# A change to a kernel

A Trainium2 kernel in raw Bass. Each change is traced through the code before it is run; then its result is given, and at the end why.

## The inputs

From the reference program:

~~~python
D_MODEL = 1024
BATCH = 1
SEQ = 512
DEPTH = 2
DEC_BATCH = 8
DEC_SEQ = 8
PAST_LEN = 2048
PAGE_SIZE = 128
N_A = DEPTH // 2
N_B = DEPTH - N_A
MEM_W = D_MODEL // 4
H_MEM = 4
MEM_HD = MEM_W // H_MEM
N_MEM = 256
RET_HD = 128
H_RET = (D_MODEL - MEM_W) // RET_HD
RET_W = H_RET * RET_HD
RET_CHUNK = 128
V_HD = 128
H_MLA = (D_MODEL - MEM_W) // V_HD
MLA_W = H_MLA * V_HD
Q_LORA = 384
KV_LORA = 256
NOPE = 128
ROPE = 64
Q_BLOCK = 128
D_FF = 4 * D_MODEL
ROPE_BASE = 10000.0
EPS = 1e-6
kernel_name = 'yoco_retention_mla_memory_decoder_step'
F32 = jnp.float32
~~~

The reference program's inputs, by name, type and shape:

~~~text
x_prompt: float32 [1, 512, 1024]
x_sample: float32 [8, 8, 1024]
mem_prompt: float32 [1, 256, 1024]
state_ret: float32 [1, 8, 6, 128, 128]
cache_mla: float32 [160, 128, 320]
cache_mem_k: float32 [2, 8, 256, 4, 64]
cache_mem_v: float32 [2, 8, 256, 4, 64]
page_table: int32 [8, 16]
a_norm1: float32 [1, 1024]
a_w_in: float32 [1, 1024, 3328]
a_w_out: float32 [1, 1024, 1024]
b_norm1: float32 [1, 1024]
b_w_in: float32 [1, 1024, 640]
b_q_norm: float32 [1, 384]
b_w_qb: float32 [1, 384, 1152]
b_w_out: float32 [1, 1024, 1024]
kv_norm: float32 [1024]
w_dkv: float32 [1024, 320]
kv_a_norm: float32 [256]
w_uk: float32 [6, 256, 128]
w_uv: float32 [6, 256, 128]
mem_norm: float32 [2, 1024]
w_mem_k: float32 [2, 1024, 256]
w_mem_v: float32 [2, 1024, 256]
mlp_norm: float32 [2, 1024]
w_up: float32 [2, 1024, 4096]
w_down: float32 [2, 4096, 1024]
final_norm: float32 [1024]
~~~

## The kernel

This version passes the check below. Parts that the changes do not touch are left out, as marked.

~~~python
from contextlib import ExitStack
import numpy as np
import concourse.bass as bass
from concourse import mybir
F32 = mybir.dt.float32
F32R = mybir.dt.float32r
I32 = mybir.dt.int32
ALU = mybir.AluOpType
ACT = mybir.ActivationFunctionType
AX = mybir.AxisListType.X
P = 128
D = 1024
KD = D // P
SEQ, NB, TS = 512, 8, 8
NS = NB * TS
ROWS = SEQ + NS
# ... lines 17 to 21 left out
H_MLA, Q_LORA, KV, NOPE, ROPE = 6, 384, 256, 128, 64
CKR = KV + ROPE
# ... lines 24 to 31 left out
TURNS = RT + 1 + H_MLA
MEM_UNITS = 2 * RT
UNITS = MEM_UNITS + RT * H_MLA
CHUNKS = 16
PAIRS = NB // 2
ITEMS = H_MLA + 2 * RT
HT = H_MLA * TS
SLOT = [0] + [(1, 2, 3, 0, 4)[(n - 1) % 5] for n in range(1, CHUNKS)]
GROUP = 8
NGROUP = D_FF // (GROUP * P)
NEW = NS
CHUNK = 512
# ... lines 44 to 67 left out
A_XH = A_RES + ACTS
# ... lines 69 to 74 left out
A_KT = A_WL + NSPLIT * KD * P * 4
A_MROW = A_KT + DEPTH * 2 * NMEM * 4
A_IDENT = A_MROW + DEPTH * 2 * 512 * 4
# ... lines 78 to 80 left out
A_RSTD = A_VEC + 256
A_SS = A_RSTD + TILE
# ... lines 83 to 117 left out
def build(nc, t, o):
    with ExitStack() as ctx:
        def sb(name, shape, dtype, where):
            size = int(np.prod(shape[1:])) * 4
# ... lines 122 to 135 left out
        ident = sb("ident", [P, P], F32, A_IDENT)
# ... lines 137 to 190 left out
        qr = takeB("qr", [P, H_MLA // 2, ROWS])
# ... lines 192 to 197 left out
        qs = takeB("qs", [P, 6, NB, HT])
        ropeCb = sb("ropeCb", [P, ROWS], F32, qs0 + 1024)
        ropeSb = sb("ropeSb", [P, ROWS], F32, qs0 + 1024 + TILE)
        rqs = sb("rqs", [P, NS], F32, A_SS + 4096)
# ... lines 202 to 229 left out
        CH = 8 * CKR * 4
        page_at = [(w, w + CH // 2) for w in (A_XL + 3 * TILE, A_RAW, A_RAW + CH, A_RAW + 2 * CH)] + [(crow_at, A_RSTD + 8192)]
        pages = [[sb(f"pages{n}_{bb}", [P, 4, CKR], F32, page_at[n][bb]) for bb in range(2)] for n in range(5)]
        cTs = [sb(f"cTs{n}", [P, 20, P], F32, A_XH + n * CH) for n in range(2)]
        mE = sb("mE", [P, 2, CHUNK], F32, A_XH + 2 * CH)
        mPT = sb("mPT", [P, 2, CHUNK], F32, A_RSTD)
        sE = sb("sE", [P, 2, CHUNK], F32, A_RSTD + 4096)
# ... lines 237 to 240 left out
        sO = sb("sO", [P, KV], F32, A_KT + 1024)
# ... lines 242 to 244 left out
        ps = ctx.enter_context(nc.psum_tensor("ps", [P, 8, 512], F32))
# ... lines 246 to 253 left out
        dve_own, act_own = sem("dve_own"), sem("act_own")
# ... lines 255 to 275 left out
        r_rows, r_act, r_dve, r_sc, r_masked, r_kv, r_st, r_up, r_state, r_o = (
            sem(f"r_{n}") for n in ("rows", "act", "dve", "sc", "masked", "kv", "st", "up", "state", "o"))
        r_var, r_std, r_norm, r_back, r_mix, r_hi, r_lo = (
            sem(f"r_{n}") for n in ("var", "std", "norm", "back", "mix", "hi", "lo"))
        b_in, uk_in, uk_tr, uk_T = sem("b_in"), sem("uk_in"), sem("uk_tr"), sem("uk_T")
# ... lines 281 to 284 left out
        ab_ps, l_q = sem("ab_ps"), sem("l_q")
        u_half, u_sc, u_max, u_exp, u_norm, u_tr, u_pt, u_pv, u_hi, u_lo = (
            sem(f"u_{n}") for n in ("half", "sc", "max", "exp", "norm", "tr", "pt", "pv", "hi", "lo"))
        pg_in = [[sem(f"pg_in{n}_{bb}") for bb in range(2)] for n in range(5)]
        uv_in, uvs_in, table_in = sem("uv_in"), sem("uvs_in"), sem("table_in")
        l_tr, l_keys_act, l_keys_dve, l_new, l_probs, l_back, l_sc, l_max, l_exp, l_alpha, l_pv, l_o, l_fin = (
            sem(f"l_{n}") for n in ("tr", "keys_act", "keys_dve", "new", "probs", "back", "sc", "max", "exp", "alpha", "pv", "o", "fin"))
# ... lines 292 to 296 left out
        def chunk_step(n):
            return 5 * (n // 4) + 1 + n % 4
        t_order = []
# ... lines 300 to 311 left out
        t_at = {what: x for x, what in enumerate(t_order)}
        def t_done(what):
            kind, n, u = what
            if kind == "keys":
                return (l_keys_dve, n + 1) if u == 3 else (l_keys_act, 4 * n + min(u, 3) + 1)
            return {"new": l_new, "probs": l_probs, "back": l_back}[kind], n + 1
# ... lines 318 to 322 left out
        def _(sp):
# ... lines 324 to 363 left out
            def load_pages(n):
                for bb in range(2):
                    for g in range(4):
                        e = (2 * (n // 4) + bb) * NPAGES + 4 * (n % 4) + g
                        page = sp.value_load(table[0:1, e:e + 1], min_val=0, max_val=t["cache_mla"].shape[0] - 1)
                        sp.dma_start(pages[SLOT[n]][bb][:, g, :],
                                     t["cache_mla"][bass.ds(page, 1), :, :].rearrange("a p n -> p (a n)")).then_inc(pg_in[SLOT[n]][bb], 16)
# ... lines 371 to 384 left out
            for n in range(1, CHUNKS):
                before = [x for x in range(n) if SLOT[x] == SLOT[n]]
                if before:
                    sp.wait_ge(l_pv, chunk_step(before[-1]) + 1)
# ... lines 389 to 392 left out
            sp.wait_ge(l_pv, chunk_step(12) + 1)
# ... lines 394 to 409 left out
        def _(pool):
# ... lines 411 to 416 left out
            def sample_memory(layer):
                m = mem[layer]
                def keys(b):
                    if b >= 4:
                        pool.wait_ge(ms_tr, NB * layer + b - 3)
                    pool.dma_start(m["kc"][:, b % 4], t["cache_mem_k"][layer, b].rearrange("(r p) h d -> p r (h d)", p=P)).then_inc(ms_kc[b % 4], 16)
# ... lines 423 to 469 left out
            pool.wait_ge(l_sc, chunk_step(14) + 1)
# ... lines 471 to 473 left out
        def _(pe):
            mm = pe.matmul
            def dense(m, hi, lo, n=HALF, i=None, ready=None, k=None, part=None, half=None, final=None):
# ... lines 477 to 495 left out
                if final in part:
                    last.then_inc(left_ready if half == 0 else acc_ready, 1)
# ... lines 498 to 520 left out
            def row_scales():
# ... lines 522 to 526 left out
                mm(ps[:, 7, 0:NS], ones[0:NS, :], t1[0:NS, SEQ:ROWS], start=True, stop=True).then_inc(ss_ps, 1)
# ... lines 528 to 549 left out
            def kv_to_rows(m):
# ... lines 551 to 553 left out
                else:
                    pe.wait_ge(ms_kT, NB)
# ... lines 556 to 581 left out
            def sample_keys(layer, b):
                kc = mem[layer]["kc"]
                pe.wait_ge(ms_kc[b % 4], 16 * (2 * layer + b // 4 + 1))
                if b >= 2:
                    pe.wait_ge(ms_kT, NB * layer + b - 1)
# ... lines 587 to 596 left out
            def sample_scores(layer, g):
                G, mb = 2 * layer + g, mem[layer]
                pe.wait_ge(ms_kT, NB * layer + 4 * g + 4)
# ... lines 600 to 629 left out
            def ret_rows(h):
# ... lines 631 to 640 left out
                mm(ps[0:NS, 6, 256:256 + NS], zk[:, SEQ:ROWS], zq[:, SEQ:ROWS], start=True, stop=True).then_inc(r_rows, 1)
# ... lines 642 to 647 left out
            def ret_kv(h):
# ... lines 649 to 653 left out
                for half in range(2):
                    rows = slice(32 * half, 32 * half + 32)
                    mm(ps[rows, 6, 0:P], aTs[:, rows], vrs[:, :], start=True, stop=False)
                for b in range(NB // 2):
                    for half in range(2):
                        rows = slice(32 * half, 32 * half + 32)
                        last = mm(ps[rows, 6, 0:P], qexp[:, 4 * half + b, :], s0[:, 4 * half + b, :], start=False, stop=(b == NB // 2 - 1))
                last.then_inc(r_kv, 1)
            def ret_update(h):
                pe.wait_ge(r_masked, h + 1)
                pe.wait_ge(r_st, h + 1)
                for half in range(2):
                    rows = slice(32 * half, 32 * half + 32)
# ... lines 667 to 675 left out
            def ret_back(h):
# ... lines 677 to 679 left out
                pe.transpose(ps[:, 6, 0:NS], onorm[0:NS, RT, :], ident[0:NS, 0:NS]).then_inc(r_back, 1)
# ... lines 681 to 829 left out
            mm(ps[:, 4, 0:NS], ones[:, :], ss[:, SEQ:ROWS], start=True, stop=True).then_inc(ss_ps, 1)
# ... lines 831 to 857 left out
            def turn(n):
                if n == 0:
                    pe.wait_ge(c_done, 1)
                    pe.wait_ge(ms_kT, 2 * NB)
                if n >= 2:
                    pe.wait_ge(*((c_row, n - 1) if n - 2 <= RT else (uk_T, n - 1 - (RT + 1))))
                bank = 4 + n % 2
                if n <= RT:
                    rows = P if n < RT else NS
                    for c in range(2):
                        pe.transpose(ps[0:rows, bank, P * c:P * c + P], cT[:, c, P * n:P * n + rows], ident[:, :])
                    pe.transpose(ps[0:rows, bank, 2 * P:2 * P + 64], krz[0:64, 0, P * n:P * n + rows], ident[0:64, 0:64]).then_inc(c_tr, 1)
                elif n < TURNS:
                    if n == RT + 1:
                        pe.wait_ge(uk_in, 32)
                    for c in range(2):
                        last = pe.transpose(ps[:, bank, P * c:P * c + P], uk[:, c, n - RT - 1, :], ident[:, :])
# ... lines 875 to 880 left out
            def key_or_value(e):
                if e >= 4:
                    pe.wait_ge((kv_act, kv_dve)[e % 2], (e - 4) // 2 + 1)
                for c in range(2):
                    if e < H_MLA:
                        last = mm(ps[:, e % 4, 0:SEQ], uk[:, c, e, :], cT[:, c, 0:SEQ], start=(c == 0), stop=(c == 1))
                    else:
                        r, half = (e - H_MLA) // 2, (e - H_MLA) % 2
# ... lines 889 to 898 stand in the diff
            pe.wait_ge(ms_lo, 4)
            for c in range(2):
# ... lines 901 to 906 stand in the diff
                if not 0 <= q < MEM_UNITS:
                    return
                if q >= 2:
                    pe.wait_ge(u_exp, q - 1)
                i, b = q // 2, q % 2
                mm(ps[:, q % 2, 0:256], qm[0:64, b, P * i:P * i + P], kT[0:64, 1, b, :], start=True, stop=True).then_inc(u_half, 1)
            def unit_scores(q):
# ... lines 914 to 921 left out
                else:
                    i, h = (q - MEM_UNITS) // H_MLA, (q - MEM_UNITS) % H_MLA
                    keys = P * (i + 1)
                    mm(ps[:, q % 2, 0:keys], qn[:, h, P * i:P * i + P], kn[:, h, 0:keys], start=True, stop=False)
                    last = mm(ps[:, q % 2, 0:keys], qr[:, h // 2, P * i:P * i + P], krz[:, h % 2, 0:keys], start=False, stop=True)
                last.then_inc(u_sc, 1)
            def unit_turn(q):
# ... lines 929 to 933 left out
                if q < MEM_UNITS:
                    for r in range(2):
                        for a in range(2):
                            last = pe.transpose(ps[:, 2, P * (2 * r + a):P * (2 * r + a) + P],
                                                mE[:, q % 2, 256 * a + P * r:256 * a + P * r + P], ident[:, :])
                else:
                    for j in range((q - MEM_UNITS) // H_MLA + 1):
                        last = pe.transpose(ps[:, 2, P * j:P * j + P], mE[:, q % 2, P * j:P * j + P], ident[:, :])
                last.then_inc(u_tr, 1)
            def unit_values(q):
# ... lines 944 to 951 left out
                            h = a + 2 * (q % 2)
                            last = mm(ps[64 * a:64 * a + 64, 3, 0:P], mrow[:, 1, r, MEM_W + 64 * h:MEM_W + 64 * h + 64],
                                      mPT[:, q % 2, 256 * r + P * a:256 * r + P * a + P], start=(r == 0), stop=(r == 1))
                else:
                    i, h = (q - MEM_UNITS) // H_MLA, (q - MEM_UNITS) % H_MLA
# ... lines 957 to 994 stand in the diff
                    for bb in range(2):
                        kk = cT[:, c, SEQ:ROWS] if c < 2 else krz[:, 0, SEQ:ROWS]
                        last = mm(ps[64 * bb:64 * bb + HT, 6, 0:NEW], qs[:, c, 2 * pair + bb, :], kk, start=(c == 0), stop=(c == 2))
                last.then_inc(l_sc, 1)
            def page_scores(n):
                if not 0 <= n < CHUNKS:
                    return
                s = chunk_step(n)
                pe.wait_ge(l_q, 2)
                pe.wait_ge(l_exp, s)
                pe.wait_ge(l_keys_act, 4 * n + 4)
                pe.wait_ge(l_keys_dve, n + 1)
                for odd in range(2):
                    for c in range(3):
                        for bb in range(2):
                            x = 10 * bb + 2 * (2 * odd + c)
                            last = mm(ps[64 * bb:64 * bb + HT, 6, :].rearrange("p (g o k) -> p o g k", g=2, o=2)[:, odd],
                                      qs[:, 3 * odd + c, 2 * (n // 4) + bb, :], cTs[n % 2][:, x:x + 2, :],
                                      start=(c == 0), stop=(c == 2))
                last.then_inc(l_sc, 1)
            def new_values(n):
                if not (0 <= n < CHUNKS and n % 4 == 0):
# ... lines 1017 to 1021 left out
                for bb in range(2):
                    last = mm(ps[64 * bb:64 * bb + 64, 7, 0:KV], sPT[0:NEW, s % 2, 0, 64 * bb:64 * bb + 64], crow[0:NS, RT, 0:KV],
                              start=True, stop=True)
                last.then_inc(l_pv, 1)
            def page_values(n):
                if not 0 <= n < CHUNKS:
                    return
                s = chunk_step(n)
                pe.wait_ge(l_probs, n + 1)
                pe.wait_ge(l_o, s)
                for g in range(4):
                    for bb in range(2):
# ... lines 1034 to 1051 stand in the diff
                new_values(n - 1)
                turned("keys", n, 4)
                unit_scores(2 * (n + 1))
                if n % 4 == 2 and n > 2:
                    turned("back", n // 4 - 1)
                unit_turn(2 * n)
                turned("probs", n - 1)
# ... lines 1059 to 1061 left out
            dense(M_OUT[1], tiles(mh), tiles(ml), half=0)
            turned("back", PAIRS - 1)
            dense(M_OUT[1] + 1, tiles(mh), tiles(ml), half=0)
            pe.wait_ge(uvs_in, 32)
            pe.wait_ge(l_back, PAIRS)
            pe.wait_ge(l_exp, 5 * PAIRS)
# ... lines 1068 to 1072 left out
            for first, stop in ((0, 2), (2, RT + 1)):
# ... lines 1074 to 1076 left out
                for r in range(first, stop):
                    rows = P if r < RT else NS
                    last = mm(ps[0:rows, 7, 64 * r:64 * r + 64], ss[:, P * r:P * r + rows], ones[:, 0:64], start=True, stop=True)
# ... lines 1080 to 1082 left out
                for n in range(2 * first, 2 * stop):
                    r, g = n // 2, n % 2
                    rows = P if r < RT else NS
                    if n >= 7:
                        pe.wait_ge((y_row_dve, y_row_act)[(n - 7) % 2], (n - 7) // 2 + 1)
                    for j in range(4):
                        last = pe.transpose(ps[0:rows, (n + 4) % 7, P * j:P * j + P], ytmp[:, 4 * g + j, P * r:P * r + rows], ident[:, :])
                    last.then_inc(y_tr, 1)
        @block.scalar
        def _(act):
            own = Count(act_own)
            def do(ins, count=own):
                ins.then_inc(count.sem, 1)
                count.n += 1
                act.wait_ge(count.sem, count.value())
            C = {s: Count(s) for s in (whi_ready, q_free, x_hi, sq_ready, h_hi, std_ready, mem_hi, kv_rows, gate_tanh, me_exp, me_pt,
                                       me_hi, ms_kT, ms_exp, ms_pt, ms_hi, r_act, r_std, r_hi, qa_hi, res_act, memT_taken,
                                       kv_act, u_exp, u_pt, u_hi, l_keys_act, l_new, l_exp, l_alpha, uv_hi, y_ready, y_rms, y_row_act, y_sq)}
            f = act.activation
            def w_head(m, i=None):
# ... lines 1103 to 1106 left out
                do(f(wh[:, m % 2, 0:k, :], raw[:, m % NRAW, 0:k, :], ACT.Copy), C[whi_ready])
# ... lines 1108 to 1117 left out
            def head(dst, src, g, count):
                do(f(dst, src, ACT.Copy, scale=gain[:, g:g + 1]), count)
# ... lines 1120 to 1126 left out
            def x_squares(r):
                act.wait_ge(x_in[r], 16)
                rows, src = (P, xrow[:, r, :]) if r < RT else (NS, xsrow[:, :])
# ... lines 1130 to 1165 left out
            def sample_keys(layer, b):
                act.wait_ge(ms_tr, NB * layer + b + 1)
# ... lines 1168 to 1297 left out
            def out_and_mlp(layer, g_next):
# ... lines 1299 to 1307 left out
                def group(base, i=None):
# ... lines 1309 to 1314 left out
                    for j in range(KD):
                        m = m0 + base + GROUP + j
                        if last and m == M_END - 1:
                            for c in range(2):
# ... lines 1319 to 1323 left out
                                do(f(ytmp[:, j, part], res[:, j, part], ACT.Copy, scale=gain[:, G_FIN + j:G_FIN + j + 1]), C[y_ready])
                        elif last:
# ... lines 1326 to 1329 left out
                            else:
                                do(f(ytmp[:, j, :], res[:, j, :], ACT.Copy, scale=gain[:, G_FIN + j:G_FIN + j + 1]), C[y_ready])
# ... lines 1332 to 1358 left out
            do(f(rqs[:, :], ps[:, 4, 0:NS], ACT.Sqrt, bias=EPS, scale=1.0 / Q_LORA))
            do(f(vec[:, 42:42 + RT], ps[:, 5, 0:64 * RT:64], ACT.Sqrt, bias=EPS, scale=1.0 / Q_LORA), C[std_ready])
            def qb_tile(n):
# ... lines 1362 to 1371 left out
                if j < H_MLA:
                    act.wait_ge(acc_ready, m + 1)
                    do(f(halves(qn[:, j, :]), acc(m), ACT.Copy), C[q_free])
# ... lines 1375 to 1387 left out
            sample_keys(1, 6)
            sample_keys(1, 7)
            qb_tile(5)
            qb_tile(6)
            sample_exp(1, 1)
            qb_tile(7)
# ... lines 1394 to 1402 stand in the diff
                else:
                    r, half = (e - H_MLA) // 2, (e - H_MLA) % 2
                    do(f(vrowB[:, r, 3 * P * half:3 * P * half + 3 * P], ps[:, e % 4, 0:3 * P], ACT.Copy), C[kv_act])
            def unit_exp(q):
                if not 0 <= q < UNITS:
# ... lines 1408 to 1417 left out
                else:
                    i = (q - MEM_UNITS) // H_MLA
                    keys = P * (i + 1)
                    do(f(mE[:, q % 2, 0:keys], ps[:, q % 2, 0:keys], ACT.Exp, bias=vec[:, v + 4:v + 5], scale=vec[:, 48 + i:49 + i],
                         accum_out=vec[:, v + 8:v + 9]), C[u_exp])
            def unit_turn(q):
# ... lines 1424 to 1428 left out
                keys = CHUNK if q < MEM_UNITS else P * ((q - MEM_UNITS) // H_MLA + 1)
                do(f(mPT[:, q % 2, 0:keys], ps[:, 2, 0:keys], ACT.Copy), C[u_pt])
            def unit_values(q):
                if not 0 <= q < UNITS:
                    return
# ... lines 1434 to 1447 stand in the diff
                x, s = t_at["new", n // 4, 0], 5 * (n // 4)
                act.wait_ge(l_tr, x + 1)
                if s >= 2:
                    act.wait_ge(l_pv, s - 1)
                do(f(sPT[0:NEW, s % 2, 0, :], ps[0:NEW, 4 + x % 2, 0:P], ACT.Copy), C[l_new])
            def sample_exp(s):
                act.wait_ge(l_max, s + 1)
                if s >= 2:
                    old = t_at["new", (s - 2) // 5, 0] if (s - 2) % 5 == 0 else t_at["probs", 4 * ((s - 2) // 5) + (s - 2) % 5 - 1, 0]
                    act.wait_ge(l_tr, old + 1)
                    act.wait_ge(l_o, s - 1)
                width = CHUNK if s % 5 else NEW
                do(f(sE[:, s % 2, 0:width], ps[:, 6, 0:width], ACT.Exp, bias=vec[:, 32 + s % 3:33 + s % 3], scale=MLA_SCALE,
                     accum_out=vec[:, 36 + s % 2:37 + s % 2]), C[l_exp])
# ... lines 1462 to 1474 stand in the diff
                unit_values(2 * (n - 1))
                unit_turn(2 * (n - 1) + 1)
                keys(n, 4)
                if 0 <= n < CHUNKS and n % 4 == 0:
                    sample_exp(5 * (n // 4))
                unit_exp(2 * n + 1)
                unit_exp(2 * (n + 1))
            unit_values(UNITS - 1)
            act.wait_ge(l_pv, chunk_step(13) + 1)
# ... lines 1484 to 1486 left out
            do(f(mh[:, 0:H_MLA, SEQ:ROWS], ps[:, 6, 0:H_MLA * NS].rearrange("p (h r) -> p h r", h=H_MLA), ACT.Copy), C[uv_hi])
            out_and_mlp(1, None)
            for first, stop in ((0, 2), (2, RT + 1)):
# ... lines 1490 to 1495 left out
                for r in range(first, stop):
                    rows = P if r < RT else NS
                    act.wait_ge(y_tr, 2 * r + 2)
                    do(f(yrow[r][0:rows, 512:D], ps[0:rows, (2 * r + 5) % 7, :], ACT.Copy, scale=vec[0:rows, 56 + r:57 + r]), C[y_row_act])
                    dst = o["y_p"][0, P * r:P * r + P, 512:D] if r < RT else o["y_s"].rearrange("b t d -> (b t) d")[:, 512:D]
                    act.dma_start(dst, yrow[r][0:rows, 512:D]).then_inc(y_out_act, 16)
        @block.vector
        def _(dve):
            own = Count(dve_own)
            def do(ins, count=own):
                ins.then_inc(count.sem, 1)
                count.n += 1
                dve.wait_ge(count.sem, count.value())
            C = {s: Count(s) for s in (wlo_ready, acc_free, diag_ready, scale_taken, sq_used, mem_lo, x_lo, h_lo,
                                       me_max, me_norm, me_lo, ms_q, ms_max, ms_o, ms_lo, r_dve, r_masked, r_st, r_state, r_var, r_norm, r_mix, r_lo,
                                       c_done, c_row, qa_lo, qr_ready, uk_T, kv_dve, l_q, u_max, u_norm, u_lo,
                                       l_keys_dve, l_probs, l_back, l_max, l_o, l_fin, uv_lo, y_inv, y_row_dve, y_res, y_ss)}
            tt, stt, ts, copy = dve.tensor_tensor, dve.scalar_tensor_tensor, dve.tensor_scalar, dve.tensor_copy
            def w_tail(m, i=None):
                dve.wait_ge(whi_ready, at(m + 1, i))
                k = k_tiles(m)
                do(tt(wl[:, m % 2, 0:k, :], raw[:, m % NRAW, 0:k, :], wh[:, m % 2, 0:k, :].bitcast(F32), ALU.subtract), C[wlo_ready])
            def tail(dst, src, g, hi, count):
                do(stt(dst, src, gain[:, g:g + 1], hi.bitcast(F32), ALU.mult, ALU.subtract), count)
            def add_squares(first, n=ROWS):
                dve.wait_ge(sq_ready, C[sq_used].n + 1)
                if first is None:
                    do(tt(ss[:, 0:n], ss[:, 0:n], sq[:, 0:n], ALU.add), C[sq_used])
# ... lines 1524 to 1530 left out
            def scaled(m, out, r):
                dve.wait_ge(acc_ready, m + 1)
                do(tt(halves(out), acc(m), halves(r), ALU.mult), C[acc_free])
# ... lines 1534 to 1648 left out
            def ret_out(h):
                def rows(n):
# ... lines 1651 to 1664 left out
            def ret_back(h):
                dve.wait_ge(r_back, h + 1)
                turned = ps[:, 5:7, :].rearrange("p a b -> p (a b)")[:, 0:ROWS]
# ... lines 1668 to 1838 left out
            def rotary(m, outs, r, signal, between=None):
                dve.wait_ge(acc_ready, m + 1)
                do(tt(halves(t1[:, :]), acc(m), halves(ropeCb[:, :]), ALU.mult))
                if between is not None and between < M_OUT[1]:
                    w_tail(between)
                for a in range(4):
                    b = 32 * (a ^ 1)
                    do(tt(halves(t2[32 * a:32 * a + 32, :]), acc(m)[b:b + 32], halves(ropeSb[b:b + 32, :]), ALU.mult), C[acc_free] if a == 3 else own)
                if r is None:
                    do(tt(outs, t1[:, :], t2[:, :], ALU.add), signal)
                    return
                do(tt(t1[:, :], t1[:, :], t2[:, :], ALU.add))
                for nth, (out, a, b) in enumerate(outs):
                    do(tt(out, t1[a:b, :], r[a:b, :], ALU.mult), signal if nth == len(outs) - 1 else own)
            dve.wait_ge(b_in, 16 * 4)
            for m in range(M_KV, M_QB):
# ... lines 1855 to 1862 left out
                elif m == M_KV + 2:
                    do(dve.memset(krz[:, :, :], 0.0))
                    rotary(m, ((krz[0:64, 0, :], 0, 64), (krz[64:P, 1, :], 64, P)), rstd[:, :], own)
                elif m < M_BIN + 3:
# ... lines 1867 to 1881 left out
            def qb_tile(n):
                m, j = M_QB + n, QB[n]
                if n == 0:
                    w_tail(m + 1)
                    invert(6, rqs[:, :])
                    rows = vec[:, 42:42 + RT]
                    do(dve.reciprocal(rows, rows))
                    do(ts(vec[:, 48:48 + RT], rows, MLA_SCALE, None, ALU.mult))
                    do(ts(vec[:, 52:52 + RT], rows, -MLA_SCALE, None, ALU.mult))
                if j >= H_MLA:
                    rotary(m, qr[:, j - H_MLA, :], None, C[qr_ready], m + 2)
                elif m + 2 < M_OUT[1]:
# ... lines 1894 to 1902 left out
            sample_norm(1, 0)
            sample_max(1, 1)
            qb_tile(6)
            sample_sum(1, 1)
            sample_low(1, 0)
# ... lines 1908 to 1916 stand in the diff
                    do(copy(crow[0:rows, k, :], ps[0:rows, 4 + k % 2, 0:CKR]), C[c_row])
                elif k < TURNS:
                    dve.wait_ge(uk_tr, k - RT)
                    do(copy(ukT[:, k - RT - 1, :], ps[:, 4 + k % 2, 0:KV]), C[uk_T])
                if k % 2:
                    dve.wait_ge(kv_ps, k + 1)
                    if k < H_MLA:
                        do(copy(kn[:, k, :], ps[:, k % 4, 0:SEQ]), C[kv_dve])
# ... lines 1925 to 1953 stand in the diff
                v = 16 * (q % 2)
                dve.wait_ge(u_sc, q + 1)
                if q < MEM_UNITS:
                    do(dve.reduce_max(vec[:, v:v + 2], ps[:, q % 2, :].rearrange("p (b m) -> p b m", b=2), AX))
                    do(ts(vec[:, v + 4:v + 6], vec[:, v:v + 2], -MEM_SCALE, None, ALU.mult), C[u_max])
                else:
                    i = (q - MEM_UNITS) // H_MLA
                    last = ps[:, q % 2, P * i:P * i + P]
                    do(tt(last, last, diag[:, :], ALU.add))
                    do(dve.reduce_max(vec[:, v:v + 1], ps[:, q % 2, 0:P * (i + 1)], AX))
                    do(ts(vec[:, v + 4:v + 5], vec[:, v:v + 1], vec[:, 52 + i:53 + i], None, ALU.mult), C[u_max])
            def unit_norm(q):
# ... lines 1966 to 1969 left out
                if q < MEM_UNITS:
                    do(dve.reciprocal(vec[:, v + 12:v + 14], vec[:, v + 8:v + 10]))
                    E = mE[:, q % 2, :].rearrange("p (b m) -> p b m", b=2)
                    do(tt(E, E, vec[:, v + 12:v + 14].unsqueeze(2).to_broadcast([P, 2, NMEM]), ALU.mult), C[u_norm])
# ... lines 1974 to 1977 left out
            def unit_values(q):
# ... lines 1979 to 1982 left out
                do(tt(ml[:, h, P * i:P * i + P], ps[:, 3, 0:P], mh[:, h, P * i:P * i + P].bitcast(F32), ALU.subtract), C[u_lo])
            def keys(n, u):
                if not 0 <= n < CHUNKS:
                    return
                x = t_at["keys", n, u]
                dve.wait_ge(l_tr, x + 1)
                if n >= 2:
                    dve.wait_ge(l_sc, chunk_step(n - 2) + 1)
                do(copy(cTs[n % 2][:, 4 * u:4 * u + 4, :], ps[:, 4 + x % 2, :].rearrange("p (g k) -> p g k", g=4)), C[l_keys_dve])
            def probs(n):
                if not 0 <= n < CHUNKS:
                    return
                x, s = t_at["probs", n, 0], chunk_step(n)
                dve.wait_ge(l_tr, x + 1)
# ... lines 1997 to 1999 left out
            def back(n):
                x = t_at["back", n, 0]
                dve.wait_ge(l_tr, x + 1)
                dve.wait_ge(u_pv, MEM_UNITS)
                for bb in range(2):
                    b = 2 * n + bb
                    do(copy(ols[:, :, :, TS * b:TS * b + TS],
                            ps[:, 4 + x % 2, 0:2 * P].rearrange("p (c x) -> p c x", c=2)[:, :, 64 * bb:64 * bb + H_MLA * TS].rearrange("p c (h t) -> p c h t", t=TS)),
                       C[l_back] if bb else own)
            def sample_max(s):
                dve.wait_ge(l_sc, s + 1)
                width = CHUNK if s % 5 else NEW
                if s % 5 == 0:
                    do(tt(ps[:, 6, 0:NEW], ps[:, 6, 0:NEW], newmask[:, s // 5, :], ALU.add))
# ... lines 2014 to 2018 left out
            def sample_update(s):
# ... lines 2020 to 2026 left out
                    alpha = vec[:, 38 + s % 2:39 + s % 2]
                    do(stt(vec[:, 40:41], vec[:, 40:41], alpha, total, ALU.mult, ALU.add))
                    do(stt(sA[:, :], sA[:, :], alpha, ps[:, 7, 0:KV], ALU.mult, ALU.add), C[l_o])
                if s % 5 == 4:
                    do(dve.reciprocal(vec[:, 41:42], vec[:, 40:41]))
# ... lines 2032 to 2037 stand in the diff
                if 0 <= n - 2 < CHUNKS and (n - 2) % 4 == 0:
                    sample_update(5 * ((n - 2) // 4))
                unit_norm(2 * (n - 1) + 1)
                unit_norm(2 * n)
                unit_values(2 * (n - 2) + 1)
                if 0 <= n - 1 < CHUNKS:
# ... lines 2044 to 2057 stand in the diff
            sample_update(chunk_step(CHUNKS - 1))
            w_tail(M_OUT[1] + 1)
            back(PAIRS - 1)
            dve.wait_ge(uv_hi, 1)
            do(tt(ml[:, 0:H_MLA, SEQ:ROWS], ps[:, 6, 0:H_MLA * NS].rearrange("p (h r) -> p h r", h=H_MLA),
                  mh[:, 0:H_MLA, SEQ:ROWS].bitcast(F32), ALU.subtract), C[uv_lo])
            out_and_mlp(1, None)
            for first, stop in ((0, 2), (2, RT + 1)):
# ... lines 2066 to 2070 left out
                for r in range(first, stop):
                    rows = P if r < RT else NS
                    dve.wait_ge(y_tr, 2 * r + 1)
                    do(ts(yrow[r][0:rows, 0:512], ps[0:rows, (2 * r + 4) % 7, :], vec[0:rows, 56 + r:57 + r], None, ALU.mult), C[y_row_dve])
def constants():
    f = np.float32
    def rope_tables(half, heads):
        pos = np.concatenate([np.arange(SEQ), np.tile(PAST + np.arange(TS), NB)]).astype(f)
        inv = (f(10000.0) ** (-np.arange(half, dtype=f) / f(half))).astype(f)
        ang = (pos[None, :] * inv[:, None]).astype(f)
        cos, sin = np.cos(ang).astype(f), np.sin(ang).astype(f)
        return np.tile(np.concatenate([cos, cos]), (heads, 1)), np.tile(np.concatenate([sin, -sin]), (heads, 1))
# ... lines 2083 to 2091 left out
    same = (r[:, None] // TS == r[None, :] // TS) & (r[None, :] >= r[:, None])
    c["c_maskS"] = np.where(same[None], g ** np.maximum(r[None, None, :] - r[None, :, None], 0) * RET_SCALE, 0.0).transpose(1, 0, 2).astype(f)
    qdec = np.concatenate([np.array(DECAY)[:, None] ** (i[None] + 1.0), np.array(DECAY)[:, None] ** (r[None] % TS + 1.0)], 1)
    c["c_qdec"] = np.broadcast_to(qdec[None], (P,) + qdec.shape).astype(f)
    kd = np.array(DECAY)[None, :] ** (P - 1.0 - i[:, None]) * RET_SCALE
    kds = np.array(DECAY)[None, :] ** (TS - 1.0 - (i[:, None] % TS)) * RET_SCALE
    c["c_kdec"] = np.concatenate([kd, kds], 1).astype(f)
    c["c_blkq"] = np.broadcast_to((r[None, 0:NS // 2] // TS == np.arange(NB // 2)[:, None])[None], (P, NB // 2, NS // 2)).astype(f)
    c["c_blkv"] = (r[:, None] // TS % (NB // 2) == np.arange(NB // 2)[None, :]).astype(f)
    c["c_diag"] = np.where(j[None, :] <= i[:, None], 0.0, -1e30).astype(f)
    row = np.arange(P)
    nm = np.zeros((P, 4, NEW), f)
    for pair in range(4):
        b = 2 * pair + row // 64
        ok = (r[None, :] // TS == b[:, None]) & (r[None, :] % TS <= row[:, None] % TS)
# ... lines 2107 to 2111 left out
_OUTS = [("y_p", (1, SEQ, D)), ("y_s", (NB, TS, D)), ("ret_p", (1, 1, H_RET, P, P)), ("ckr_p", (1, SEQ, CKR)),
         ("mem_k", (DEPTH, 1, NMEM, H_MEM, MEM_HD)), ("mem_v", (DEPTH, 1, NMEM, H_MEM, MEM_HD)),
         ("ret_s", (1, NB, H_RET, P, P)), ("ckr_s", (NB, TS, CKR))]
def kernel(**inputs):
# ... lines 2116 to 2123 left out
    t = {n: nc.dram_tensor(f"in_{n}", a.shape, mybir.dt.from_np(a.dtype), kind="ExternalInput").ap() for n, a in arrays.items()}
    o = {n: nc.dram_tensor(f"out_{n}", shape, F32, kind="ExternalOutput").ap() for n, shape in _OUTS}
# ... lines 2126 to 2128 left out
~~~

## The check

Each version is built for the chip and then run in the instruction-level simulator with its race detector on. The run must end, and the outputs must be finite and agree with the reference within bounds. A version can fail by a data race, a semaphore race, a deadlock, NaN or inf, wrong values, a read of memory that it has not written, or a refusal by the build. The simulator fills memory that was never written with NaN and refuses most reads of bytes that still belong to an earlier tile.

## Change 1, to the kernel above

~~~diff
--- before.py
+++ after.py
@@ -889,10 +889,41 @@
                         last = mm(ps[:, e % 4, 0:3 * P], cT[:, c, P * r:P * r + P],
                                   uv[:, c, 3 * half:3 * half + 3, :].rearrange("p h v -> p (h v)"), start=(c == 0), stop=(c == 1))
                 last.then_inc(kv_ps, 1)
+            def turned(kind, n, u=0):
+                if (kind, n, u) not in t_at:
+                    return
+                x = t_at[kind, n, u]
+                if x >= 2:
+                    pe.wait_ge(*t_done(t_order[x - 2]))
+                bank = 4 + x % 2
+                if kind == "keys":
+                    if u in (0, 2):
+                        pe.wait_ge(pg_in[SLOT[n]][u // 2], 64 * SLOT[:n + 1].count(SLOT[n]))
+                    for g in range(4):
+                        bb, k, two = (4 * u + g) // 10, (4 * u + g) % 10 // 2, g % 2
+                        rows = pages[SLOT[n]][bb][:, 2 * two:2 * two + 2, :].rearrange("p g n -> p (g n)")
+                        last = pe.transpose(ps[:, bank, P * g:P * g + P], rows[:, P * k:P * k + P], ident[:, :])
+                elif kind == "probs":
+                    s = chunk_step(n)
+                    pe.wait_ge(l_exp, s + 1)
+                    for g in range(4):
+                        last = pe.transpose(ps[:, bank, P * g:P * g + P], sE[:, s % 2, P * g:P * g + P], ident[:, :])
+                elif kind == "new":
+                    pe.wait_ge(l_exp, 5 * n + 1)
+                    last = pe.transpose(ps[0:NEW, bank, 0:P], sE[:, n % 2, 0:NEW], ident[:, :])
+                else:
+                    pe.wait_ge(l_fin, n + 1)
+                    for c in range(2):
+                        last = pe.transpose(ps[:, bank, P * c:P * c + P], sO[:, P * c:P * c + P], ident[:, :])
+                last.then_inc(l_tr, 1)
             for k in range(ITEMS):
                 if k < TURNS:
                     turn(k)
                 key_or_value(k)
+                if k >= TURNS:
+                    if k == TURNS:
+                        pe.wait_ge(uk_T, H_MLA)
+                    turned("keys", 0, k - TURNS)
                 if k == 1:
                     sample_back(1, 1)
             pe.wait_ge(uk_T, H_MLA)
@@ -901,6 +932,7 @@
                 for h in range(H_MLA):
                     last = mm(ps[:, 6 + c, NS * h:NS * h + NS], ukT[:, h, P * c:P * c + P], qn[:, h, SEQ:ROWS], start=True, stop=True)
             last.then_inc(ab_ps, 1)
+            turned("keys", 0, 3)
             pe.wait_ge(kv_act, ITEMS // 2)
             pe.wait_ge(kv_dve, ITEMS // 2)
             def unit_half(q):
@@ -957,38 +989,11 @@
                     for j in range(i + 1):
                         last = mm(ps[:, 3, 0:P], vrowB[:, j, P * h:P * h + P], mPT[:, q % 2, P * j:P * j + P], start=(j == 0), stop=(j == i))
                 last.then_inc(u_pv, 1)
-            def turned(kind, n, u=0):
-                if (kind, n, u) not in t_at:
-                    return
-                x = t_at[kind, n, u]
-                if x >= 2:
-                    pe.wait_ge(*t_done(t_order[x - 2]))
-                bank = 4 + x % 2
-                if kind == "keys":
-                    if u in (0, 2):
-                        pe.wait_ge(pg_in[SLOT[n]][u // 2], 64 * SLOT[:n + 1].count(SLOT[n]))
-                    for g in range(4):
-                        bb, k, two = (4 * u + g) // 10, (4 * u + g) % 10 // 2, g % 2
-                        rows = pages[SLOT[n]][bb][:, 2 * two:2 * two + 2, :].rearrange("p g n -> p (g n)")
-                        last = pe.transpose(ps[:, bank, P * g:P * g + P], rows[:, P * k:P * k + P], ident[:, :])
-                elif kind == "probs":
-                    s = chunk_step(n)
-                    pe.wait_ge(l_exp, s + 1)
-                    for g in range(4):
-                        last = pe.transpose(ps[:, bank, P * g:P * g + P], sE[:, s % 2, P * g:P * g + P], ident[:, :])
-                elif kind == "new":
-                    pe.wait_ge(l_exp, 5 * n + 1)
-                    last = pe.transpose(ps[0:NEW, bank, 0:P], sE[:, n % 2, 0:NEW], ident[:, :])
-                else:
-                    pe.wait_ge(l_fin, n + 1)
-                    for c in range(2):
-                        last = pe.transpose(ps[:, bank, P * c:P * c + P], sO[:, P * c:P * c + P], ident[:, :])
-                last.then_inc(l_tr, 1)
             def new_scores(n):
                 if not (0 <= n < CHUNKS and n % 4 == 0):
                     return
                 pair, s = n // 4, 5 * (n // 4)
-                pe.wait_ge(l_q, 1)
+                pe.wait_ge(l_q, 2)
                 if s:
                     pe.wait_ge(l_exp, s)
                 for c in range(3):
@@ -1034,18 +1039,21 @@
                         last = mm(ps[64 * bb:64 * bb + 64, 7, 0:KV], sPT[:, s % 2, g, 64 * bb:64 * bb + 64], pages[SLOT[n]][bb][:, g, 0:KV],
                                   start=(g == 0), stop=(g == 3))
                 last.then_inc(l_pv, 1)
+            def next_keys(n, u):
+                if n > 0:
+                    turned("keys", n, u)
             for n in range(-1, CHUNKS + 2):
-                turned("keys", n, 0)
+                next_keys(n, 0)
                 page_scores(n - 1)
-                turned("keys", n, 1)
-                turned("keys", n, 2)
+                next_keys(n, 1)
+                next_keys(n, 2)
                 page_values(n - 2)
                 unit_values(2 * (n - 1))
                 if n % 4 == 1:
                     turned("new", n // 4)
                 unit_turn(2 * (n - 1) + 1)
                 unit_half(2 * n + 1)
-                turned("keys", n, 3)
+                next_keys(n, 3)
                 unit_scores(2 * n + 1)
                 new_scores(n)
                 unit_half(2 * (n + 1))
@@ -1394,9 +1402,19 @@
             sample_heads(1, 0)
             sample_turn(1, 1)
             qb_tile(8)
+            def keys(n, u):
+                if not 0 <= n < CHUNKS:
+                    return
+                x = t_at["keys", n, u]
+                act.wait_ge(l_tr, x + 1)
+                if n >= 2:
+                    act.wait_ge(l_sc, chunk_step(n - 2) + 1)
+                do(f(cTs[n % 2][:, 4 * u:4 * u + 4, :], ps[:, 4 + x % 2, :].rearrange("p (g k) -> p g k", g=4), ACT.Copy), C[l_keys_act])
             for e in range(0, ITEMS, 2):
                 if e == 2:
                     sample_heads(1, 1)
+                if e == 12:
+                    keys(0, 0)
                 act.wait_ge(kv_ps, e + 1)
                 if e < H_MLA:
                     do(f(kn[:, e, :], ps[:, e % 4, 0:SEQ], ACT.Copy), C[kv_act])
@@ -1434,14 +1452,6 @@
                 act.wait_ge(u_pv, q + 1)
                 i, h = unit_place(q)
                 do(f(mh[:, h, P * i:P * i + P], ps[:, 3, 0:P], ACT.Copy), C[u_hi])
-            def keys(n, u):
-                if not 0 <= n < CHUNKS:
-                    return
-                x = t_at["keys", n, u]
-                act.wait_ge(l_tr, x + 1)
-                if n >= 2:
-                    act.wait_ge(l_sc, chunk_step(n - 2) + 1)
-                do(f(cTs[n % 2][:, 4 * u:4 * u + 4, :], ps[:, 4 + x % 2, :].rearrange("p (g k) -> p g k", g=4), ACT.Copy), C[l_keys_act])
             def new_probs(n):
                 if not (0 <= n < CHUNKS and n % 4 == 0):
                     return
@@ -1462,13 +1472,18 @@
                 if s % 5:
                     do(f(vec[:, 38 + s % 2:39 + s % 2], vec[:, 32 + (s - 1) % 3:33 + (s - 1) % 3], ACT.Exp,
                          bias=vec[:, 32 + s % 3:33 + s % 3], scale=-1.0), C[l_alpha])
+            def next_keys(n, u):
+                if n > 0:
+                    keys(n, u)
+            keys(0, 1)
+            keys(0, 2)
             act.wait_ge(out_dma, 16 * 2 * DEPTH)
             for n in range(-1, CHUNKS + 1):
-                keys(n, 0)
+                next_keys(n, 0)
                 unit_values(2 * (n - 2) + 1)
                 unit_turn(2 * (n - 1))
-                keys(n, 1)
-                keys(n, 2)
+                next_keys(n, 1)
+                next_keys(n, 2)
                 new_probs(n - 1)
                 if 0 <= n - 1 < CHUNKS:
                     sample_exp(chunk_step(n - 1))
@@ -1908,9 +1923,24 @@
             qb_tile(7)
             qb_tile(8)
             sample_norm(1, 1)
+            def norms(rows, heads):
+                size = rows.stop - rows.start
+                return rqs[rows, :].rearrange("p (b t) -> p b t", t=TS).unsqueeze(1).to_broadcast([size, heads, NB, TS])
+            def rope_queries(half, which):
+                for a in range(2):
+                    do(tt(qs[64 * half:64 * half + 64, which, :, :].rearrange("p b (j a t) -> p a j b t", a=2, t=TS)[:, a],
+                          qr[64 * a:64 * a + 64, :, SEQ:ROWS].rearrange("p j (b t) -> p j b t", t=TS),
+                          norms(slice(64 * a, 64 * a + 64), H_MLA // 2), ALU.mult))
             for k in range(ITEMS):
                 if k == 3:
                     sample_low(1, 1)
+                if k == 6:
+                    do(dve.memset(qs[64:P, 2, :, :], 0.0))
+                    do(dve.memset(qs[0:64, 3, :, :], 0.0))
+                if k == 8:
+                    rope_queries(0, 2)
+                if k == 10:
+                    rope_queries(1, 5)
                 if k <= RT:
                     rows = P if k < RT else NS
                     dve.wait_ge(c_tr, k + 1)
@@ -1925,29 +1955,10 @@
                     else:
                         r, half = (k - H_MLA) // 2, (k - H_MLA) % 2
                         do(copy(vrowB[:, r, 3 * P * half:3 * P * half + 3 * P], ps[:, k % 4, 0:3 * P]), C[kv_dve])
-            do(dve.memset(qs[64:P, 2, :, :], 0.0))
-            do(dve.memset(qs[0:64, 3, :, :], 0.0))
-            def norms(rows, heads):
-                size = rows.stop - rows.start
-                return rqs[rows, :].rearrange("p (b t) -> p b t", t=TS).unsqueeze(1).to_broadcast([size, heads, NB, TS])
-            def rope_queries(half, which):
-                for a in range(2):
-                    do(tt(qs[64 * half:64 * half + 64, which, :, :].rearrange("p b (j a t) -> p a j b t", a=2, t=TS)[:, a],
-                          qr[64 * a:64 * a + 64, :, SEQ:ROWS].rearrange("p j (b t) -> p j b t", t=TS),
-                          norms(slice(64 * a, 64 * a + 64), H_MLA // 2), ALU.mult))
             def latent_queries(half, which, c, count=own):
                 rows, src = (slice(0, P), slice(0, P)) if half is None else (slice(64 * half[0], 64 * half[0] + 64), slice(64 * half[1], 64 * half[1] + 64))
                 do(tt(qs[rows, which, :, :].rearrange("p b (h t) -> p h b t", t=TS),
                       ps[src, 6 + c, 0:H_MLA * NS].rearrange("p (h b t) -> p h b t", h=H_MLA, t=TS), norms(src, H_MLA), ALU.mult), count)
-            rope_queries(0, 2)
-            rope_queries(1, 5)
-            dve.wait_ge(ab_ps, 1)
-            latent_queries(None, 0, 0)
-            latent_queries(None, 1, 1, C[l_q])
-            latent_queries((1, 0), 3, 0)
-            latent_queries((0, 1), 4, 0)
-            latent_queries((1, 0), 4, 1)
-            latent_queries((0, 1), 5, 1, C[l_q])
             def unit_max(q):
                 if not 0 <= q < UNITS:
                     return
@@ -2032,6 +2043,15 @@
                     if s >= 5:
                         dve.wait_ge(l_tr, t_at["back", s // 5 - 1, 0] + 1)
                     do(ts(sO[:, :], sA[:, :], vec[:, 41:42], None, ALU.mult), C[l_fin])
+            dve.wait_ge(ab_ps, 1)
+            latent_queries(None, 0, 0)
+            latent_queries(None, 1, 1, C[l_q])
+            unit_max(0)
+            keys(0, 3)
+            latent_queries((1, 0), 3, 0)
+            latent_queries((0, 1), 4, 0)
+            latent_queries((1, 0), 4, 1)
+            latent_queries((0, 1), 5, 1, C[l_q])
             dve.wait_ge(out_dma, 16 * 2 * DEPTH)
             for n in range(-1, CHUNKS + 1):
                 probs(n - 2)
@@ -2044,14 +2064,16 @@
                     sample_max(chunk_step(n - 1))
                 if 0 <= n - 2 < CHUNKS:
                     sample_update(chunk_step(n - 2))
-                keys(n, 3)
+                if n > 0:
+                    keys(n, 3)
                 unit_values(2 * (n - 1))
                 if 0 <= n < CHUNKS and n % 4 == 0:
                     sample_max(5 * (n // 4))
                 unit_max(2 * n + 1)
                 if n % 4 == 2 and n > 2:
                     back(n // 4 - 1)
-                unit_max(2 * (n + 1))
+                if n >= 0:
+                    unit_max(2 * (n + 1))
             probs(CHUNKS - 1)
             unit_values(UNITS - 1)
             w_tail(M_OUT[1])
~~~

### Trace

1. Hunks in order.
- PE: `turned` moves above the `ITEMS` loop. For `k >= TURNS` the loop calls `turned("keys", 0, k - TURNS)` after a `uk_T` wait. It touches PSUM banks 4 and 5, `pages`, `pg_in`, `l_tr`.
- PE: `turned("keys", 0, 3)` follows the `ab_ps` increment.
- PE: the old `turned` goes; `new_scores` waits `l_q` 2 in place of 1 (bank 6).
- PE: `next_keys` drops chunk 0, u = 0..3, from the main loop.
- ACT: `keys` moves up; `keys(0, 0)` runs at `e == 12`; `keys(0, 1)` and `keys(0, 2)` run before the `out_dma` wait; the loop uses `next_keys`. Writes `cTs[0]`.
- DVE: the two `qs` memsets run at k = 6, `rope_queries` at k = 8 and 10.
- DVE: the latent queries move behind all definitions, with `unit_max(0)` and `keys(0, 3)` between the first and second `l_q` increments.
- DVE: the loop drops `keys(0, 3)` and `unit_max(0)`.

2. Loop numbers. SEQ is 512 and P is 128, so RT = 4, the value also implied by `TURNS = RT + 1 + H_MLA` running row turns 0 to 4. TURNS = 11 and ITEMS = 6 + 8 = 14. Thus k = 11, 12, 13 give u = 0, 1, 2, and u = 3 follows the loop. The body of `t_order` is left out. The old main loop issued (0,0), (0,1), (0,2), (0,3) first at n = 0, and no other kind can precede them, since `new` starts at n = 1; the positions are taken as x = 0..3, on banks 4, 5, 4, 5.

3. Can bank 4 or 5 still be read when the key transposes start? Turn 10 wrote bank 4 and turn 9 bank 5. Neither x = 0 nor x = 1 waits on a former entry. The added `pe.wait_ge(uk_T, H_MLA)` at k = 11 needs six `C[uk_T]` increments, and the sixth is DVE's copy of turn 10. `c_row` copies precede it on DVE, whose `do` waits for each instruction. So both banks are drained. Sample memory readers on ACT end at e == 2, and `key_or_value(10)` has waited `kv_act` >= 4, that is e = 6. DVE's `sample_low(1, 1)` at k = 3 lies before the sixth `uk_T`.

4. Does that wait starve? DVE at k = 10 runs `rope_queries(1, 5)` and waits `uk_tr` 6, which turn 10 on PE supplies before item 11. At k = 9 DVE needs `kv_ps` 10, also already issued. `key_or_value(11)` wants `kv_dve` 4 (k = 1, 3, 5, 7). Nothing on DVE up to there needs a later PE instruction.

5. Next, k = 12 and 13. `key_or_value(12)` wants `kv_act` 5, reached at e = 8; x = 1 has no wait. `key_or_value(13)` wants `kv_dve` 5, reached at k = 9. For u = 2, x = 2 waits `t_done(("keys", 0, 0))` = (`l_keys_act`, 1). ACT at e == 12 runs `keys(0, 0)` first, waiting `l_tr` 1, already issued at k = 11. ACT then waits `kv_ps` 13, issued before k = 13's turn. No cycle.

6. After the loop. PE writes the products into banks 6 and 7 and then `turned("keys", 0, 3)`, x = 3, waits `l_keys_act` 2. ACT's `keys(0, 1)` comes straight after its item loop and before `out_dma`, needing only `l_tr` 2. DVE's `keys(0, 3)` needs `l_tr` 4 and reads bank 5. At n = 0 PE's u = 4, x = 4, waits (`l_keys_act`, 3), from `keys(0, 2)`. ACT's u = 4 remains in its loop, making 4 per chunk, which agrees with `4 * n + 4`.

7. Could `unit_max(0)` block DVE before the second `l_q`? It waits `u_sc` 1. PE issues `unit_scores(0)` at n = -1, after `kv_act` 7 and `kv_dve` 7, both produced by the item loops. At n = -1 `new_scores` and `page_scores` return at once, so no `l_q` wait stands before it. The head of `unit_scores` is left out; its printed companions wait on `u_exp` only from q = 2. PE next reaches `new_scores(0)`, wanting `l_q` 2, by which time DVE is past `unit_max(0)`, and `keys(0, 3)` has its `l_tr` 4. Later `u_max` order stays 0, 1, 2.

8. Bank 6 conflict: the second latent group reads `ps[src, 6 + c, ...]` while `new_scores` writes bank 6. The Trainium skill's PSUM page makes concurrent access of one bank and quadrant by two engines an error. With `l_q` 2, whose increment is on the last latent read, the write comes after all reads. Bank 7's first write, by the values, comes later still. The raise to 2 is what the rearrangement requires.

9. Is `cTs[0]` free earlier? It takes 20 × 128 × 4 = 10240 bytes at `A_XH`, where split activations were held. PE's dense reads precede the transposes in its stream, and the Trainium skill's TensorE page says matmuls complete in program order, so `l_tr` 1 covers them. DVE readers of that range before k = 10 are covered through `uk_T`. DVE at k = 11 to 13 touches only PSUM and `vrowB`. Which buffers else lie there is left out.

10. The removed cover of `out_dma`: chunk 0's `cTs` writes for u = 0 to 3 and `unit_max(0)`'s `vec` writes now precede `16 * 2 * DEPTH`. Four DMAs match memory keys and values for two layers, and `mrow` at `A_MROW` has room for both per layer, outside the `A_XH` block. The source lines are left out, so this stays a residual risk; the printed layout shows no overlap.

11. `qs` written early: `ropeCb` and `ropeSb` overlay it from `qs0 + 1024`. Their printed readers are DVE `rotary` calls, the last in `qb_tile(8)` or earlier, each completed by `do` before the item loop. `rqs`, read by `norms`, was inverted in `qb_tile(0)`, and `qr` was written by DVE itself. The two memset halves do not overlap `rope_queries(0, 2)` on partitions 0 to 63 or `(1, 5)` on 64 to 127. The same-partition operand pairs are unchanged.

12. `pages[0]` arrives by `pg_in`: u = 0 waits 64 for bb 0, and u = 2 waits 64 for bb 1, whose tiles start at 4u + g = 10. Four DMAs of 16 meet that. What SP waits for before `load_pages(0)` is left out; a wait on `ab_ps` there would be circular, but slot 0 sits past three tiles of `A_XL`, beyond the 384-row query latent, which suits an early load.

13. Names: ACT's `keys` is defined before `e == 12`; DVE's `keys`, `unit_max` and `latent_queries` precede their new calls; `turned` uses only outer names. No operand form is new.

14. Weighing: no printed line yields a fault. The riskiest new access is the transpose into bank 4 at k = 11, closed by `pe.wait_ge(uk_T, H_MLA)`, followed by the early `cTs[0]` write, closed by `act.wait_ge(l_tr, x + 1)`. The remaining doubt is unseen: the load of chunk 0 and other tenants of `A_XH` and `qs`. The forecast is a pass.

Verdict before the run: it passes the check (chance of passing: 84 in 100).

### Result

The version passed the check.

## Why change 1 passed

A near version failed with a data race:

~~~text
PsumBankConflict: PSUM bank conflict (core 0): DVE READ(ps) and the earlier PE WRITE(ps) both use PSUM bank 6, partitions 0-31, and nothing orders them: the earlier instruction is PE instruction #6106 and engine DVE is only synchronized with PE instructions through #6099.
Prior Instruction I-7698 :  PE Matmult out=[dt.float32@ps_set+3072:[[4096, 48], [1, 64]]] in=[dt.float32@krz_97_set+512:[[1152, 128], [1, 64]], dt.float32@qs_104_set+768:[[2304, 128], [1, 48]]] start_tensor_calc=False stop_tensor_calc=True tile_size=(128, 64) tile_position=(0, 0) 
[cut]
~~~

From that version to this one:

~~~diff
--- before.py
+++ after.py
@@ -994,5 +994,5 @@
                     return
                 pair, s = n // 4, 5 * (n // 4)
-                pe.wait_ge(l_q, 1)
+                pe.wait_ge(l_q, 2)
                 if s:
                     pe.wait_ge(l_exp, s)
~~~

The easiest place to break is PSUM bank 6. DVE reads the latent products from it through `ps[src, 6 + c, ...]`, and `new_scores` then overwrites it. The change puts `unit_max(0)` and `keys(0, 3)` between the two `C[l_q]` increments. The second group, starting with `latent_queries((1, 0), 3, 0)`, still reads bank 6 after `l_q` reaches 1. `pe.wait_ge(l_q, 2)` waits for the last of those reads.

The near version waited for 1. Its message names a PE write at offset 3072 = 6 × 512, from `krz` and `qs` at 768 = 2 × 8 × 48. That is the c = 2, bb = 0 product of `new_scores(0)`. The DVE reader is not named; it is likely `latent_queries((1, 0), 3, 0)`, whose source is partitions 0 to 63.

In the kernel before this change, a wait for 1 was likely enough by a chain. ACT's `keys(0, 0)` came after `unit_exp(0)`, which likely waits for `unit_max(0)` (its head is left out), and DVE ran that after all six latent calls. PE's `turned("keys", 0, 2)` waited for `l_keys_act` 1 before `new_scores(0)`. Moving `keys(0, 0)` early cut this chain, and so did running `unit_max(0)` ahead of the second latent group.

The deciding rule, two engines on one bank and quadrant must be ordered, comes from the message and the Trainium skill's PSUM page.

The trace in hindsight. The forecast was right. Step 8 decided it: the second `l_q` increment sits on the last latent read, so waiting for 2 orders the overwrite of bank 6. It did not say why 1 had sufficed before. Step 2 took the positions x = 0..3 without the body of `t_order`. Steps 7, 9, 10 and 12 leaned on left-out lines: the head of `unit_scores`, other tenants of `A_XH`, the sources of the `out_dma` transfers, and what precedes `load_pages(0)`. The pass settles those doubts for the simulated run, not for a chip.

To carry over. When a change moves work ahead of a loop or splits a run of reads around other work, recheck each wait whose count covered only part of those reads. Its protection may have come through a chain on another engine that the move cuts.
